# A change to a kernel

A Trainium2 kernel in Tile. Each change is traced through the code before it is run; then its result is given, and at the end why.

## The inputs

From the reference program:

~~~python
D_MODEL = 1024
BATCH = 1
SEQ = 256
DEPTH = 2
N_MIXERS = 2
HEAD_SIZE = 64
N_HEADS = D_MODEL // HEAD_SIZE
DECAY_LORA = 64
ICLR_LORA = 64
GATE_LORA = 160
GN_EPS = 64e-5
LRU_WIDTH = D_MODEL
LRU_BLOCK = 256
LRU_BLOCKS = LRU_WIDTH // LRU_BLOCK
CONV_WIDTH = 4
LRU_C = 8.0
D_FF = 7 * D_MODEL // 2
N_EXPERTS = 8
TOP_K = 2
NORM_EPS = 1e-6
N_RWKV = (DEPTH + 1) // 2
N_LRU = DEPTH // 2
N_DENSE = (DEPTH + 1) // 2
N_MOE = DEPTH // 2
kernel_name = 'hybrid_rwkv7_rglru_moe_adaln'
_drawn_inputs = setup_inputs
def setup_inputs(seed: int = 0) -> dict:
    key = jax.random.key(seed)
    counter = [0]
    def nxt():
        counter[0] += 1
        return jax.random.fold_in(key, counter[0])
    def nrm(shape, scale):
        return jax.random.normal(nxt(), shape, jnp.float32) * scale
    def unif(shape, lo, hi):
        return jax.random.uniform(nxt(), shape, jnp.float32, lo, hi)
    D, F, E, W = D_MODEL, D_FF, N_EXPERTS, LRU_WIDTH
    NR, NL, ND, NM = N_RWKV, N_LRU, N_DENSE, N_MOE
    u = unif((NL, W), 0.9, 0.999)
    a_base = u ** (1.0 / LRU_C)
    lam = jnp.log(a_base) - jnp.log1p(-a_base)
    return {
        'x': nrm((BATCH, SEQ, D), 1.0),
        'c': nrm((BATCH, D), 1.0),
        'ada_w': nrm((DEPTH, D, 6 * D), 0.1 * D ** -0.5),
        'ada_b': nrm((DEPTH, 6 * D), 0.01),
        'norm_g': 1.0 + nrm((DEPTH, 2, D), 0.05),
        'final_g': 1.0 + nrm((D,), 0.05),
        'rwkv_mu': unif((NR, 6, D), 0.0, 1.0),
        'rwkv_w_rkv': nrm((NR, 3, D, D), D ** -0.5),
        'rwkv_w_o': nrm((NR, D, D), D ** -0.5),
        'rwkv_w0': unif((NR, D), -6.0, -1.0),
        'rwkv_w1': nrm((NR, D, DECAY_LORA), 0.1 * D ** -0.5),
        'rwkv_w2': nrm((NR, DECAY_LORA, D), 0.1 * DECAY_LORA ** -0.5),
        'rwkv_a0': nrm((NR, D), 0.1),
        'rwkv_a1': nrm((NR, D, ICLR_LORA), D ** -0.5),
        'rwkv_a2': nrm((NR, ICLR_LORA, D), 0.1 * ICLR_LORA ** -0.5),
        'rwkv_g1': nrm((NR, D, GATE_LORA), D ** -0.5),
        'rwkv_g2': nrm((NR, GATE_LORA, D), GATE_LORA ** -0.5),
        'rwkv_k_k': 0.85 + nrm((NR, D), 0.05),
        'rwkv_k_a': 1.0 + nrm((NR, D), 0.05),
        'rwkv_r_k': nrm((NR, N_HEADS, HEAD_SIZE), 0.1),
        'rwkv_gn_w': 1.0 + nrm((NR, D), 0.05),
        'rwkv_gn_b': nrm((NR, D), 0.01),
        'lru_w_in': nrm((NL, D, 2 * W), D ** -0.5),
        'lru_conv_w': nrm((NL, CONV_WIDTH, W), CONV_WIDTH ** -0.5),
        'lru_conv_b': nrm((NL, W), 0.01),
        'lru_w_gates': nrm((NL, LRU_BLOCKS, LRU_BLOCK, 2 * LRU_BLOCK), LRU_BLOCK ** -0.5),
        'lru_b_gates': nrm((NL, LRU_BLOCKS, 2 * LRU_BLOCK), 0.01),
        'lru_lam': lam,
        'lru_w_out': nrm((NL, W, D), W ** -0.5),
        'ffn_w_gu': nrm((ND, D, 2 * F), D ** -0.5),
        'ffn_w_d': nrm((ND, F, D), F ** -0.5),
        'moe_w_router': nrm((NM, D, E), D ** -0.5),
        'moe_b_router': nrm((NM, E), 0.01),
        'moe_w_gu': nrm((NM, E, D, 2 * F), D ** -0.5),
        'moe_w_d': nrm((NM, E, F, D), F ** -0.5),
    }
def setup_inputs(seed=0):
    import zlib
    import numpy as np
    out = dict(_drawn_inputs(seed))
    spreads = {}
    factors = {'rwkv_w1': 8.0,
     'rwkv_w2': 8.0,
     'rwkv_gn_b': 2.911,
     'lru_b_gates': 24.279,
     'moe_b_router': 3.216}
    for name, (base, spread) in spreads.items():
        noise = np.random.default_rng([zlib.crc32(name.encode()), seed]).standard_normal(out[name].shape)
        drawn = base * np.exp(spread * noise) if base else spread * noise
        out[name] = __import__('jax').numpy.asarray(drawn.astype(out[name].dtype))
    for name, factor in factors.items():
        out[name] = (out[name] * factor).astype(out[name].dtype)
    return out
~~~

## The kernel

This version passes the check below. Parts that the changes do not touch are left out, as marked.

~~~python
import math
from contextlib import ExitStack
import concourse.bass as bass
import concourse.tile as tile
from concourse import mybir
F32 = mybir.dt.float32
F32R = mybir.dt.float32r
BF16 = mybir.dt.bfloat16
I32 = mybir.dt.int32
AF = mybir.ActivationFunctionType
ALU = mybir.AluOpType
AX = mybir.AxisListType
PSUM = bass.MemoryType.PSUM
P = 128
D = 1024
T = 256
KT = D // P
H = 16
# ... lines 19 to 22 left out
CAP = 128
KAPPA = math.exp(-0.5)
# ... lines 25 to 30 left out
VC = {n: 8 * i for i, n in enumerate(_VECS)}
# ... lines 32 to 43 left out
class Stream:
# ... lines 45 to 51 left out
    def add(self, ap, ncols, hook=None, whole=False, cut=False):
        o = 0
        while o < ncols:
            w = min(self.rcols, ncols - o)
            if hook is not None or whole:
                self.items.append(("hook" if hook else "whole", ap, o, w, hook))
            else:
                for q in range(0, w, self.pcols):
                    self.items.append(("cut" if cut else "piece", ap, o, w, q))
            o += w
# ... lines 62 to 66 left out
    def grow(self, pool, at=0):
# ... lines 68 to 79 left out
    def _emit(self, k):
        nc = self.nc
        kind, ap, o, w, x = self.items[k]
        if kind in ("hook", "whole"):
            rt = self.raw()
# ... lines 85 to 105 left out
    def next(self):
        while True:
            k = self.used
            self.used += 1
            seen = sum(1 for t in self.items[k + 1:self.emitted] if t[0] != "hook")
            while self.emitted < len(self.items) and (self.emitted <= k or seen < self.ahead):
                if self.emitted > k and self.items[self.emitted][0] != "hook":
                    seen += 1
                self._emit(self.emitted)
                self.emitted += 1
            r = self.out.pop(k)
            if r is not None:
                return r
class RawQueue:
    def __init__(self, nc, pool, bufs):
        self.nc, self.pool, self.bufs = nc, pool, bufs
        self.items, self.tiles, self.used = [], [], 0
    def add(self, ap):
        self.items.append(ap)
# ... lines 125 to 130 left out
    def next(self):
        self.load(self.used + self.bufs)
        self.used += 1
        return self.tiles[self.used - 1]
def overflow(tc, io, raw, mod, hh, hl, posm, msk, cmb, xt, gt2, iota, ident):
    nc = tc.nc
    V, S, TE = nc.vector, nc.scalar, nc.tensor
    with ExitStack() as ox:
        op = ox.enter_context(tc.tile_pool(name="ovf", bufs=1))
        pg = ox.enter_context(tc.tile_pool(name="psOv", bufs=1, space=PSUM))
# ... lines 141 to 200 left out
def kernel_body(tc, io, out, dbg=None):
    nc = tc.nc
    dbg = dbg or {}
    V, S, G, TE = nc.vector, nc.scalar, nc.gpsimd, nc.tensor
    def mm(o, l, r, start, stop):
        TE.matmul(o, l, r, start=start, stop=stop)
# ... lines 207 to 210 left out
    def dump(name, ap):
        if name in dbg:
            nc.sync.dma_start(dbg[name], ap)
    ctx = ExitStack()
    with ctx:
# ... lines 216 to 218 left out
        def vc(n, j):
            return vec[:, VC[n] + j:VC[n] + j + 1]
        ident = vec[:, VC["ident"]:VC["ident"] + P]
        cst = cp.tile([P, NCST], F32, name="cst")
        def cc(n, w):
            return cst[:, CC[n]:CC[n] + w]
        mask, tri, iota, smask = cc("mask", 256).rearrange("p (j t) -> p j t", j=2), cc("tri", 128), cc("iota", 128), cc("smask", 256)
        lt8 = cc("lt8", 64).rearrange("p (a b) -> p a b", a=8)
        ind = cc("ind", 256).rearrange("p (c h) -> p c h", c=8)
# ... lines 228 to 240 left out
        condr = cp.tile([P, D], F32, name="condr")
        mods = cp.tile([P, 12, 8], F32, name="mods")
        def mod(l, seg, ct=None):
            m = l * 6 + seg
            return mods[:, m, :] if ct is None else mods[:, m, ct:ct + 1]
        def ada_cols(rt, l, seg, c0, n, behind=None):
            dst = mod(l, seg)
            for z in range(n):
                src = rt[:, z * D:(z + 1) * D]
                ins = V.scalar_tensor_tensor(src, src, 1.0, condr, ALU.mult, ALU.mult, accum_out=dst[:, c0 + z:c0 + z + 1])
                if behind is not None:
                    order(tc, ins, behind[1])
            cs = slice(c0, c0 + n)
            col = lambda nm: vec[:, VC[nm] + c0:VC[nm] + c0 + n]
            V.scalar_tensor_tensor(dst[:, cs], dst[:, cs], 0.0 if seg in (0, 3) else 1.0, col(f"b{l}{seg}"), ALU.add, ALU.add)
            if seg in (1, 4):
                V.tensor_tensor(dst[:, cs], dst[:, cs], col(f"ng{l}{seg // 4}"), ALU.mult)
        def ada(st, l, seg):
            st.add(io["ada"][l, seg], KT * D, lambda rt, o, w: ada_cols(rt, l, seg, o // D, w // D, st.behind))
        def rows(cols, dst, pool, psp, ptag, nm, dtag="diag", dbufs=1, pbufs=None):
            for half in range(2):
                dg = pool.tile([P, 512], F32, tag=dtag, name=f"dg{nm}{half}", bufs=dbufs)
                V.tensor_tensor(dg.rearrange("p (a b) -> p a b", a=4), ident[:, None, :].broadcast_to([P, 4, P]),
                                cols[:, half * 4:half * 4 + 4, None].broadcast_to([P, 4, P]), ALU.mult)
                ps = psp.tile([P, 512], F32, tag=ptag, name=f"rw{nm}{half}", bufs=pbufs)
                mm(ps, ones, dg, True, True)
                S.copy(dst[:, half * 512:(half + 1) * 512], ps)
        def rstd(pool, src, junk, nm):
            ss = pool.tile([P, 1], F32, tag="ssq", name="ssq" + nm)
            S.activation(junk, src, AF.Square, accum_out=ss)
            S.activation(ss, ss, AF.Sqrt, bias=eps_n, scale=1.0 / D)
            V.reciprocal(ss, ss)
            return ss
        def rstd_halves(ssh):
            rs = ssh[:, 0:1]
            V.tensor_tensor(rs, rs, ssh[:, 1:2], ALU.add)
            S.activation(rs, rs, AF.Sqrt, bias=eps_n, scale=1.0 / D)
# ... lines 278 to 281 left out
        def add_half(pool, nm, i, n, ps, gtr, ssh, bufs=None):
            sl = slice(n * 512, (n + 1) * 512)
            tmp = pool.tile([P, 512], F32, tag="rtmp", name=f"rt{nm}{n}{i}", bufs=bufs)
            a = V.tensor_tensor(tmp, ps, gtr[:, sl], ALU.mult)
            V.tensor_tensor(xt[:, i, sl], xt[:, i, sl], tmp, ALU.add)
            return a, S.activation(tmp, xt[:, i, sl], AF.Square, accum_out=ssh[:, n:n + 1])
        def norm_t(pool, psp, ptag, nm, i, ssh):
            xn = pool.tile([P, D], F32, tag="xn", name=f"xn{nm}{i}")
            rs = rstd_halves(ssh)
            S.activation(xn[:, 0:512], xt[:, i, 0:512], AF.Copy, scale=rs)
            V.tensor_scalar(xn[:, 512:D], xt[:, i, 512:D], rs, None, ALU.mult)
            pss = []
            for c2 in range(2):
                ps = psp[c2].tile([P, 4, P], F32, tag=ptag[c2], name=f"ntp{nm}{i}{c2}")
                for q in range(4):
                    ct = c2 * 4 + q
                    TE.transpose(ps[:, q, :], xn[:, ct * P:(ct + 1) * P], ident)
                pss.append(ps)
            return pss
        def norm_m(pool, nm, i, pss, xh, xl, l, seg):
            tk = slice(i * P, (i + 1) * P)
            for c2, ps in enumerate(pss):
                h = [pool.tile([P, 2, P], F32, tag=f"hsp{z}", name=f"hsp{nm}{i}{c2}{z}", bufs=2) for z in range(2)]
                for z in range(2):
                    ct = c2 * 4 + 2 * z
                    V.tensor_scalar(h[0][:, z, :], ps[:, 2 * z, :], mod(l, seg + 1, ct), mod(l, seg, ct), ALU.mult, ALU.add)
                    S.activation(h[1][:, z, :], ps[:, 2 * z + 1, :], AF.Identity, bias=mod(l, seg, ct + 1),
                                 scale=mod(l, seg + 1, ct + 1))
                for z in range(2):
                    cs = slice(c2 * 4 + z, c2 * 4 + 4, 2)
                    a = S.copy(xh[:, cs, tk], h[z])
                    b = V.tensor_tensor(xl[:, cs, tk], h[z], xh[:, cs, tk].bitcast(F32), ALU.subtract)
            return a, b
        xpool = ctx.enter_context(tc.tile_pool(name="xp", bufs=1, side="right"))
        hp = ctx.enter_context(tc.tile_pool(name="xhl", bufs=1, side="right"))
        xt = xpool.tile([P, 2, D], F32, name="xt")
        wkr = ExitStack()
        raw = wkr.enter_context(tc.tile_pool(name="rawA", bufs=4, side="right"))
        psx = ExitStack()
# ... lines 321 to 326 stand in the diff
        pk = rk.enter_context(tc.tile_pool(name="wkk", bufs=2, side="right"))
        r3 = ExitStack()
        p3 = r3.enter_context(tc.tile_pool(name="wk3", bufs=1, side="right"))
        r4 = ExitStack()
        p4 = r4.enter_context(tc.tile_pool(name="wk4", bufs=1, side="right"))
        wk = ExitStack()
        pl = wk.enter_context(tc.tile_pool(name="wkl", bufs=1))
        q = RawQueue(nc, raw, 4)
        for z in range(4):
            q.add(io["ada"][0, 1, :, z * 2048:(z + 1) * 2048])
            q.add(io["ada"][0, 0, :, z * 2048:(z + 1) * 2048])
# ... lines 338 to 353 stand in the diff
            rt = q.next()
            ada_cols(rt, 0, seg, 2 * z, 2)
        nc.sync.dma_start(vec, io["vec"])
        nc.sync.dma_start(condr, io["c"].broadcast_to([P, D]))
        q.load(1)
        nc.sync.dma_start(xt, x_src)
        q.load(2)
        S.activation(condr, condr, AF.Silu)
        hT = p3.tile([P, KT, T + 1], F32, name="hT")
        xx = pmv.tile([P, KT, T], F32, name="xx")
        V.memset(hT[:, :, 0:1], 0.0)
        Lw = p4.tile([P, KT, 288], F32, name="Lw")
        nc.sync.dma_start(Lw, io["lora1"].rearrange("p (k n) -> p k n", k=KT))
        q.load(4)
        indT = p2.tile([32, KT, P], F32, name="indT", bufs=1)
        wa2 = pk.tile([P, D], F32, name="wa2", bufs=1)
        Lm = p4.tile([P, KT, 288], F32, name="Lm")
        for j, o, w in ((3, 0, 64), (4, 64, 64), (5, 128, 160)):
            m = VC[f"mu{j}"]
            G.tensor_tensor(Lm[:, :, o:o + w], Lw[:, :, o:o + w], vec[:, m:m + 8, None].broadcast_to([P, KT, w]), ALU.mult)
        hid = pk.tile([P, 2, T], F32, name="hid", bufs=1)
        G.memset(hid, 0.0)
        s2 = cp.tile([P, 8], F32, name="s2")
# ... lines 377 to 381 left out
        S.activation(z1, z1, AF.Exp, scale=-1.0)
# ... lines 383 to 394 left out
        bgh = vec[:, VC["bg"]:VC["bg"] + 16]
        V.tensor_scalar(bgh, bgh, 0.5, None, ALU.mult)
        xnT = []
        xn0 = [p4.tile([P, D], F32, name=f"xn0{i}") for i in range(2)]
        for i in range(2):
            rs = rstd(p4, xt[:, i, :], xn0[i], f"n0{i}")
            S.activation(xn0[i], xt[:, i, :], AF.Copy, scale=rs)
        for c2 in range(4):
            ps = pa.tile([P, 2, T], F32, tag=("kr", "y")[c2 % 2], name=f"ntp0{c2}")
            for z in range(2):
                ct = 2 * c2 + z
                for i in range(2):
                    TE.transpose(ps[:, z, i * P:(i + 1) * P], xn0[i][:, ct * P:(ct + 1) * P], ident)
            xnT.append(ps)
        kh = hp.tile([P, KT, T], F32R, tag="xh", name="kh")
        kl = hp.tile([P, KT, T], F32R, tag="xl", name="kl")
        def mixf(dst, j, ct):
            V.scalar_tensor_tensor(dst, xx[:, ct, :], vc(f"mu{j}", ct), hT[:, ct, 1:], ALU.mult, ALU.add)
        def mixsplit(j, nm, xh, xl, ct):
            tmp = pk.tile([P, T], F32, tag="mtmp", name=f"mt{nm}{ct}")
            mixf(tmp, j, ct)
            S.copy(xh[:, ct, :], tmp)
            V.tensor_tensor(xl[:, ct, :], tmp, xh[:, ct, :].bitcast(F32), ALU.subtract)
        lp = [pa.tile([P, 288], F32, tag="big", name=f"lp{i}") for i in range(2)]
        for z in range(4):
            ada_step(1, z)
            ada_step(0, z)
# ... lines 422 to 424 left out
            if z == 2:
                nc.sync.dma_start(indT, io["indT"].rearrange("h (c p) -> h c p", c=KT))
            for y in range(2):
                ct = 2 * z + y
                S.activation(hT[:, ct, 1:], xnT[z][:, y, :], AF.Identity, bias=mod(0, 0, ct), scale=mod(0, 1, ct))
                V.tensor_tensor(xx[:, ct, :], hT[:, ct, :T], hT[:, ct, 1:], ALU.subtract)
                mixsplit(1, "k", kh, kl, ct)
                for i in range(2):
                    mm(lp[i], hT[:, ct, 1 + i * P:1 + (i + 1) * P], Lw[:, ct, :], ct == 0, False)
                for i in range(2):
                    mm(lp[i], xx[:, ct, i * P:(i + 1) * P], Lm[:, ct, :], False, ct == KT - 1)
        dump("hT", hT)
        hs = [p4.tile([P, 288], F32, name=f"hs{i}") for i in range(2)]
        sg1 = pl.tile([P, T], F32, name="sg1")
        sg2 = pl.tile([32, T], F32, name="sg2")
        psw = pa.tile([P, T], F32, tag="tp", name="psw", bufs=1)
        psg = pa.tile([P, 2, T], F32, tag="ss", name="psg", bufs=1)
        for i in range(2):
            tk = slice(i * P, (i + 1) * P)
            S.copy(hs[i], lp[i])
            TE.transpose(psw[:, tk], hs[i][:, 0:P], ident)
            TE.transpose(psg[:, 0, tk], hs[i][:, P:2 * P], ident)
            TE.transpose(psg[0:32, 1, tk], hs[i][:, 2 * P:288], ident)
        S.activation(hid[0:64, 0, :], psw[0:64, :], AF.Tanh)
        S.copy(hid[64:128, 1, :], psw[64:128, :])
        S.activation(sg1, psg[:, 0, :], AF.Tanh, scale=0.5)
        S.activation(sg2, psg[0:32, 1, :], AF.Tanh, scale=0.5)
        V.tensor_scalar(sg1, sg1, 0.5, 0.5, ALU.mult, ALU.add)
        V.tensor_scalar(sg2, sg2, 0.5, 0.5, ALU.mult, ALU.add)
        hw0 = p2.tile([P, 4, 8], F32, name="hw0", bufs=1)
        V.tensor_scalar(hw0[:, 0, :], vec[:, VC["w0"]:VC["w0"] + 8], 0.5, None, ALU.mult)
        V.tensor_scalar(hw0[:, 1, :], vec[:, VC["a0"]:VC["a0"] + 8], 0.5, None, ALU.mult)
# ... lines 457 to 463 stand in the diff
        AR = pma.tile([P, KT, 2, 4, 64], F32, name="AR")
# ... lines 465 to 473 stand in the diff
        for c2 in range(4):
            ps = pa.tile([P, 2, T], F32, tag="kr", name=f"psk{c2}")
            rt = q.next()
            for z in range(2):
                ct = 2 * c2 + z
                wh = pk.tile([P, D], F32R, tag="wh", name=f"wkh{ct}")
                wl = pk.tile([P, D], F32R, tag="wl", name=f"wkl{ct}")
                src = rt[:, z * D:(z + 1) * D]
                S.copy(wh, src)
                V.tensor_tensor(wl, src, wh.bitcast(F32), ALU.subtract)
# ... lines 484 to 503 stand in the diff
        scl = pma.tile([P, KT, 4], F32, name="scl")
        for i in range(2):
            V.tensor_copy(scl[:, :, 2 * i:2 * i + 2], AR[:, :, i, 0:4:3, 63])
        rn = p2.tile([32, T], F32, name="rn", bufs=1)
# ... lines 508 to 514 stand in the diff
        BKt = pm.tile([P, KT, 4, 128], F32, name="BKt")
        MT = pm.tile([P, H, 4, 128], F32, name="MT")
# ... lines 517 to 607 stand in the diff
                rt = q.next()
                for kk in range(4):
# ... lines 610 to 619 stand in the diff
            ur = slice(64, 128) if par == 0 else slice(0, 64)
            for g in range(2):
# ... lines 622 to 652 stand in the diff
                V.tensor_copy(Xf[u0:u0 + 32, nh * 16:(nh + 1) * 16, 32:64], px[u0:u0 + 32])
        sv.close()
        mvx.close()
        yx = ExitStack()
        py_ = yx.enter_context(tc.tile_pool(name="yT", bufs=1, side="right"))
        yT = [py_.tile([P, KT, P], F32, name=f"yT{i}") for i in range(2)]
        ch = ExitStack()
        pc = ch.enter_context(tc.tile_pool(name="chp", bufs=2, side="right"))
        Sb = [[pc.tile([P, 4, 2, 64], F32, name=f"Sb{g}{z}", bufs=1) for z in range(2)] for g in range(2)]
        for g in range(2):
# ... lines 663 to 673 stand in the diff
            G.tensor_tensor(gv[:, i, :], gv[:, i, :], gn[:, 0:D], ALU.mult)
        Sc = [None, None]
        ys = {}
        def y_mm(c):
            par = c % 2
            tr = slice(64 * par, 64 * par + 64)
            for g in range(2):
# ... lines 681 to 687 stand in the diff
                else:
                    V.tensor_tensor(d, d, ps[tr], ALU.add)
        yn = {}
        def gnorm(i):
            b8 = lambda a: a[:, :, None].broadcast_to([P, 8, 64])
            for g in range(2):
                yc = ys[i, g]
                mu = pc.tile([P, 8], F32, tag="gmu", name=f"gmu{i}{g}")
                va = pc.tile([P, 8], F32, tag="gva", name=f"gva{i}{g}")
                y2 = pc.tile([P, 8, 64], F32, tag="y2", name=f"y2{i}{g}", bufs=1)
                V.tensor_reduce(mu, yc, AX.X, ALU.add)
                V.tensor_scalar(mu, mu, 1.0 / 64, None, ALU.mult)
                V.tensor_tensor(yc, yc, b8(mu), ALU.subtract)
                S.activation(y2, yc, AF.Square)
                V.tensor_reduce(va, y2, AX.X, ALU.add)
                S.activation(va, va, AF.Sqrt, bias=eps_g, scale=1.0 / 64)
                V.reciprocal(va, va)
                V.tensor_tensor(yc, yc, b8(va), ALU.mult)
                ycf = yc.rearrange("p h v -> p (h v)")
                cols = slice(g * 512, g * 512 + 512)
                V.tensor_tensor(ycf, ycf, gv[:, i, cols], ALU.mult)
                V.tensor_tensor(ycf, ycf, bg[:, i, cols], ALU.add)
                yn[i, g] = ycf
        def ytr(i):
            for g in range(2):
                pt = pa.tile([P, 4, P], F32, tag="big", name=f"ypt{i}{g}")
                for z in range(4):
                    TE.transpose(pt[:, z, :], yn[i, g][:, z * P:(z + 1) * P], ident)
                S.copy(yT[i][:, g * 4:g * 4 + 4, :], pt)
        for c in range(4):
            i, par = c // 2, c % 2
            ur, tr = (slice(64, 128), slice(0, 64))[::1 - 2 * par]
            pu0 = []
            for g in range(2):
                if par == 0:
                    ys[i, g] = pc.tile([P, 8, 64], F32, tag=f"ys{g}", name=f"ys{c}{g}")
                if c > 0:
                    sp = pa.tile([P, 8, 64], F32, tag="kr", name=f"as{c}{g}")
                    for m2 in range(4):
                        mm(sp[:, 2 * m2:2 * m2 + 2, :], pair(g * 4 + m2, c), Sc[g][:, m2, :, :], True, True)
                u0 = u0v[ur, i, g * 8:g * 8 + 8, :]
                if c > 0:
                    V.tensor_tensor(u0, u0, sp[ur], ALU.add)
                    S.copy(ys[i, g][tr], sp[tr])
                pu0.append(u0)
            if c > 0:
                y_mm(c - 1)
            if 0 < c < 3:
                for g in range(2):
                    for m in range(2):
                        pr = slice(64 * m, 64 * m + 64)
                        sb = scl[pr, g * 4:g * 4 + 4, c:c + 1].broadcast_to([64, 4, 64])
                        V.tensor_tensor(Sb[g][c % 2][pr, :, m, :], Sc[g][pr, :, m, :], sb, ALU.mult)
            for g in range(2):
                ps = pa.tile([P, 8, 64], F32, tag="big", name=f"v{c}{g}")
                for m in range(8):
# ... lines 744 to 759 stand in the diff
                    if c == 0:
                        (S.copy if m == 0 else V.tensor_copy)(Sn[pr, :, m, :], sps[pr])
# ... lines 762 to 769 stand in the diff
        wo = [q.next() for _ in range(4)]
        ytr(1)
        ch.close()
        pm_x.close()
        wk.close()
        rawB = ctx.enter_context(tc.tile_pool(name="rawB", bufs=5))
        spB = ctx.enter_context(tc.tile_pool(name="spB", bufs=4))
        st = Stream(tc, [rawB] * 5, [spB] * 4, 4096, 1024, 3)
        st.add(io["ffn_gu"][0], 4096)
        st.fill()
        xh = hp.tile([P, KT, T], F32R, tag="xh", name="fxh")
        xl = hp.tile([P, KT, T], F32R, tag="xl", name="fxl")
        op_ = yx.enter_context(tc.tile_pool(name="wop", bufs=2, side="right"))
        gtr = op_.tile([P, D], F32, name="gtr", bufs=1)
        rows(mod(0, 2), gtr, op_, pa, "kr", "g1")
        pss = []
        preload(AF.Sqrt)
        for i in range(2):
            for n in range(2):
                po = pa.tile([P, 512], F32, tag="y", name=f"po{n}{i}")
                for k in range(KT):
                    mm(po, yT[i][:, k, :], wo[2 * n + k // 4][:, (k % 4) * 512:(k % 4 + 1) * 512], k == 0, k == KT - 1)
                add_half(op_, "w", i, n, po, gtr, ssq[:, 1, i, :], 1)
            pss.append(norm_t(op_, (pa, pa), (("big", "big"), ("kr", "kr"))[i], "n1", i, ssq[:, 1, i, :]))
        for i in range(2):
            st.behind = norm_m(op_, "n1", i, pss[i], xh, xl, 0, 3)
        psx.close()
        yx.close()
        wkr.close()
        dump("x1", xt)
        if dbg.get("stop") == 1:
            return
        rw = ctx.enter_context(tc.tile_pool(name="rw", bufs=1, side="right"))
# ... lines 803 to 806 left out
        nc.sync.dma_start(br, io["b_router"].broadcast_to([P, E]))
        sx = ExitStack()
        spX = sx.enter_context(tc.tile_pool(name="spX", bufs=1, side="right"))
        st.parts([spX] + [spB] * 4, 4)
        fx = ExitStack()
        pf = fx.enter_context(tc.tile_pool(name="ffn", bufs=1))
        pb = fx.enter_context(tc.tile_pool(name="ffn2", bufs=2))
        pg = fx.enter_context(tc.tile_pool(name="psG", bufs=3, space=PSUM))
        pd = fx.enter_context(tc.tile_pool(name="psD", bufs=1, space=PSUM))
        gtr = pf.tile([P, D], F32, name="gtr2")
# ... lines 817 to 822 left out
        def ffn_gu(fb):
            ps = pg.tile([P, 2, T], F32, tag="g", name=f"fgu{fb}")
            for kh in range(2):
                wh, wl = st.next()
                for z in range(2):
                    for k4 in range(4):
                        k = kh * 4 + k4
                        o = k4 * 256 + z * P
                        mm3(ps[:, z, :], wh[:, o:o + P], wl[:, o:o + P], xh[:, k, :], xl[:, k, :],
# ... lines 832 to 834 left out
        for j in range(8):
# ... lines 836 to 839 left out
            if j > 0:
                ada(st, *segs[j - 1])
                st.add(io["ffn_d"][j - 1], 4096)
        hq = {}
        def ffn_act(fb, ps):
# ... lines 845 to 850 left out
            S.copy(hh, hm)
            V.tensor_tensor(hl, hm, hh.bitcast(F32), ALU.subtract)
            hq[fb] = (hh, hl)
        for j in range(8):
# ... lines 855 to 858 left out
            if 0 < j < 7:
                for q in range(4):
                    fb = 4 * (j - 1) + q
                    hh, hl = hq.pop(fb)
                    ffn_down(fb, hh, hl, st.next())
            if j == 4:
                rows(mod(0, 5), gtr, pb, pg, "g", "g2")
        V.tensor_tensor(wrs, wr, mod(1, 4)[:, :, None].broadcast_to([P, KT, E]), ALU.mult)
# ... lines 867 to 880 left out
        xh = hp.tile([P, KT, T], F32R, tag="xh", name="lxh")
        xl = hp.tile([P, KT, T], F32R, tag="xl", name="lxl")
        for i in range(2):
            tk = slice(i * P, (i + 1) * P)
            for n in range(2):
# ... lines 886 to 889 left out
                sq = add_half(pb, "f", i, n, acc[2 * i + n], gtr, ssq[:, 2, i, :])[1]
# ... lines 891 to 903 left out
        rp = rx.enter_context(tc.tile_pool(name="rt", bufs=1, side="right"))
        lx = ExitStack()
        pf = lx.enter_context(tc.tile_pool(name="lru", bufs=1))
        pb = lx.enter_context(tc.tile_pool(name="lru2", bufs=2))
        lpx = ExitStack()
        pg = lpx.enter_context(tc.tile_pool(name="psL", bufs=4, space=PSUM))
        po_ = lpx.enter_context(tc.tile_pool(name="psLo", bufs=1, space=PSUM))
# ... lines 911 to 930 left out
        for c2 in range(4):
# ... lines 932 to 938 left out
        rt = st.next()
        for n in range(4):
            cs = slice(2 * n, 2 * n + 2)
# ... lines 942 to 961 left out
        for n in range(4):
            cs = slice(2 * n, 2 * n + 2)
# ... lines 964 to 973 left out
        for c2 in range(4):
            ps = lin("g", c2)
            cs = slice(2 * c2, 2 * c2 + 2)
# ... lines 977 to 1001 left out
        hh = hp.tile([P, 2, D], F32R, tag="xh", name="mhh")
        hl = hp.tile([P, 2, D], F32R, tag="xl", name="mhl")
# ... lines 1004 to 1032 left out
        for i in range(2):
            sq = finish(i, 0, pg, "g")[1]
# ... lines 1035 to 1047 left out
        for i in range(2):
            for q in range(2):
                lo_mm(i, 1, 2 + q, last[q])
            tmp, sq = finish(i, 1, *((pg, "g"), (po_, "o00"))[i])
# ... lines 1052 to 1122 left out
        px = ctx.enter_context(ExitStack())
# ... lines 1124 to 1167 left out
        def gu_half(e, ps):
            xs = xg[e // 2]
            for q in range(4):
                wh, wl = st.next()
                for kk in range(2):
                    k = 2 * q + kk
                    cs = slice((e % 2) * CAP, (e % 2) * CAP + CAP)
# ... lines 1175 to 1284 left out
    io = {}
# ... lines 1286 to 1305 left out
    for ct in range(8):
# ... lines 1307 to 1356 left out
    io = {n: nc.dram_tensor(n, a.shape, mybir.dt.from_np(a.dtype), kind="ExternalInput").ap() for n, a in arrays.items()}
# ... lines 1358 to 1362 left out
~~~

## The check

Each version is built for the chip and then run in the instruction-level simulator with its race detector on. The run must end, and the outputs must be finite and agree with the reference within bounds. A version can fail by a data race, a semaphore race, a deadlock, NaN or inf, wrong values, a read of memory that it has not written, or a refusal by the build. The simulator fills memory that was never written with NaN and refuses most reads of bytes that still belong to an earlier tile. Tile gives a tile its slot at its first write; tiles of one tag take their slots in the order in which the code first writes them, while other ready work may be reordered; a deadlock over slots is found when the kernel is built. The race detector takes semaphore waits and drains, with what follows from them, as order. Queue order serves between TensorE's matmuls and transposes, except in the row-tile case below; on another engine it does not order a compute instruction's write after an earlier compute instruction's read, whatever the distance. It also counts as data races, when nothing orders them, two engines on one PSUM bank and 32-partition quadrant, reads included; two matmuls from different row tiles of one tiling mode into one bank and quadrant; and two Pool instructions in which different Q7 cores both read or both write the same 16 partitions, the cores being counted from each operand's start partition. A wait on an engine's compute instruction covers its earlier compute instructions. Most reads of SBUF or PSUM bytes last written under another tensor's name are refused, padding included.

## Change 1, to the kernel above

~~~diff
--- before.py
+++ after.py
@@ -321,6 +321,8 @@
         pa = psx.enter_context(tc.tile_pool(name="psA", bufs=2, space=PSUM))
         mvx = ExitStack()
         pmv = mvx.enter_context(tc.tile_pool(name="wkv", bufs=1, side="right"))
+        sv = ExitStack()
+        psv = sv.enter_context(tc.tile_pool(name="slv", bufs=1, side="right"))
         r2 = ExitStack()
         p2 = r2.enter_context(tc.tile_pool(name="wk2", bufs=2, side="right"))
         rk = ExitStack()
@@ -338,16 +340,15 @@
         for z in range(4):
             q.add(io["w_k"][:, z * 2048:(z + 1) * 2048])
             q.add(io["ada"][0, 2, :, z * 2048:(z + 1) * 2048])
-        for z in range(5):
-            if z < 4:
-                q.add(io["w_r"][:, z * 2048:(z + 1) * 2048])
-            if z > 0:
-                for seg in (3, 4):
-                    q.add(io["ada"][0, seg, :, (z - 1) * 2048:z * 2048])
+        for z in range(4):
+            q.add(io["w_r"][:, z * 2048:(z + 1) * 2048])
         for z in range(4):
             q.add(io["w_v"][:, z * 2048:(z + 1) * 2048])
         q.add(io["lora_g2"])
         q.add(io["gn"].rearrange("r d -> (r d)")[None, :].broadcast_to([P, 2 * D]))
+        for seg in (3, 4):
+            for z in range(4):
+                q.add(io["ada"][0, seg, :, z * 2048:(z + 1) * 2048])
         for z in range(4):
             q.add(io["w_o"][:, z * 2048:(z + 1) * 2048])
         def ada_step(seg, z):
@@ -457,7 +458,7 @@
         V.tensor_scalar(hw0[:, 2, :], vec[:, VC["k_a"]:VC["k_a"] + 8], 0.5, None, ALU.mult)
         V.tensor_scalar(hw0[:, 3, :], vec[:, VC["k_a"]:VC["k_a"] + 8], -0.5, 1.0, ALU.mult, ALU.add)
         r4.close()
-        rm = p2.tile([P, KT, T], F32, name="rm", bufs=1)
+        rm = psv.tile([P, KT, T], F32, tag="s0", name="rm")
         vm = xx
         pm_x = ExitStack()
         pma = pm_x.enter_context(tc.tile_pool(name="wka", bufs=1))
@@ -465,9 +466,9 @@
         def pair(ct, c, p0=0, p1=P):
             x = 2 * (c % 2)
             return AR[p0:p1, ct, c // 2, x:x + 2, :].rearrange("p x t -> p (x t)")
-        kT = p2.tile([P, KT, T], F32, name="kT", bufs=1)
-        Ei = p2.tile([P, KT, T], F32, name="Ei", bufs=1)
-        th = p2.tile([P, KT, T], F32, name="th", bufs=1)
+        kk0 = psv.tile([P, KT, T], F32, tag="s1", name="kk0")
+        kp = p2.tile([P, KT, T], F32, name="kp", bufs=1)
+        BKa = p2.tile([P, KT, 2, 4, 64], F32, name="BKa", bufs=1)
         ss = pa.tile([32, T], F32, tag="ss", name="ss", bufs=1)
         c4 = lambda ap: ap.rearrange("p (c t) -> p c t", c=4)
         ij = lambda ap: ap.rearrange("p (i j t) -> p i j t", i=2, j=2)
@@ -484,20 +485,28 @@
                 for k in range(KT):
                     mm3(ps[:, z, :], wh[:, k * P:(k + 1) * P], wl[:, k * P:(k + 1) * P], kh[:, k, :], kl[:, k, :],
                         k == 0, k == KT - 1)
-                S.copy(kT[:, ct, :], ps[:, z, :])
+                S.activation(kk0[:, ct, :], ps[:, z, :], AF.Copy, scale=vc("k_k", ct))
                 sq = pk.tile([P, T], F32, tag="sq", name=f"sq{ct}")
-                S.activation(sq, kT[:, ct, :], AF.Square, scale=vc("k_k", ct))
+                S.activation(sq, kk0[:, ct, :], AF.Square)
                 mm(ss, ind[:, ct, :], sq, ct == 0, ct == KT - 1)
                 pwa = pa.tile([P, 2, T], F32, tag="y", name=f"pwa{ct}")
                 mm(pwa.rearrange("p a t -> p (a t)"), wa2[:, ct * P:(ct + 1) * P], hid.rearrange("p a t -> p (a t)"), True, True)
                 sg = pk.tile([P, T], F32, tag="sg", name=f"sg{ct}")
                 S.activation(sg, pwa[:, 0, :], AF.Tanh, bias=hw0[:, 0, ct:ct + 1], scale=0.5)
-                S.activation(th[:, ct, :], pwa[:, 1, :], AF.Tanh, bias=hw0[:, 1, ct:ct + 1], scale=0.5)
+                th = pk.tile([P, T], F32, tag="th", name=f"th{ct}")
+                S.activation(th, pwa[:, 1, :], AF.Tanh, bias=hw0[:, 1, ct:ct + 1], scale=0.5)
                 V.tensor_scalar(sg, sg, 0.5, 0.5, ALU.mult, ALU.add)
                 cs = pk.tile([P, T], F32, tag="cs", name=f"cs{ct}")
                 V.tensor_tensor_scan(cs, smask, sg, 0.0, ALU.mult, ALU.add)
                 S.activation(AR[:, ct, :, 0:4:3, :], ij(cs), AF.Exp, scale=-KAPPA)
-                S.activation(Ei[:, ct, :], cs, AF.Exp, scale=KAPPA)
+                Ei = pk.tile([P, T], F32, tag="Ei", name=f"Ei{ct}")
+                S.activation(Ei, cs, AF.Exp, scale=KAPPA)
+                S.activation(kp[:, ct, :], th, AF.Identity, scale=hw0[:, 2, ct:ct + 1], bias=hw0[:, 3, ct:ct + 1])
+                V.tensor_tensor(kp[:, ct, :], kp[:, ct, :], ps[:, z, :], ALU.mult)
+                V.tensor_tensor(BKa[:, ct, :, 0:4:3, :], ij(kp[:, ct, :]), ij(Ei), ALU.mult)
+                V.scalar_tensor_tensor(BKa[:, ct, :, 1:3, :].rearrange("p i x t -> p i (x t)"),
+                                       th.rearrange("p (i a) -> p i a", i=2), 1.0, Ei.rearrange("p (i a) -> p i a", i=2), ALU.add, ALU.mult)
+                S.activation(kp[:, ct, :], kp[:, ct, :], AF.Copy, scale=vc("r_k", ct))
                 mixf(rm[:, ct, :], 0, ct)
                 mixf(vm[:, ct, :], 2, ct)
             ada_step(2, c2)
@@ -508,7 +517,6 @@
         V.tensor_scalar(rn, ss, 1e-24, None, ALU.max)
         S.activation(rn, rn, AF.Sqrt)
         V.reciprocal(rn, rn)
-        dump("kT", kT)
         r3.close()
         rk.close()
         pm = pm_x.enter_context(tc.tile_pool(name="wkm", bufs=1))
@@ -517,91 +525,117 @@
         bons = p2.tile([32, T], F32, name="bons", bufs=1)
         bonT = pm.tile([P, 2, H], F32, name="bonT")
         bon = pa.tile([32, T], F32, tag="ss", name="bon", bufs=1)
-        psr = {}
-        def r_mm(c2):
-            psr[c2] = pa.tile([P, 2, T], F32, tag="kr", name=f"psr{c2}")
-            rt = q.next()
+        mask2 = cc("mask", 256)
+        KO, RO = (64, 0), (0, 64)
+        def two(tl, c2, x):
+            return tl[:, 2 * c2:2 * c2 + 2, :, x, :].rearrange("p a i x t -> p (a i) x t")
+        f2 = lambda ap: ap.rearrange("p a (i x t) -> p (a i) x t", i=2, x=2)
+        psr, rts = {}, {}
+        def r_mm(ct):
+            c2, z = divmod(ct, 2)
+            if z == 0:
+                psr[c2] = pa.tile([P, 2, T], F32, tag="kr", name=f"psr{c2}")
+                rts[c2] = q.next()
+            for k in range(KT):
+                mm(psr[c2][:, z, :], rts[c2][:, z * D + k * P:z * D + (k + 1) * P], rm[:, k, :], k == 0, k == KT - 1)
+        def r_out(c2):
+            V.tensor_tensor(two(AR, c2, slice(0, 4, 3)), f2(psr[c2]), two(AR, c2, slice(0, 4, 3)), ALU.mult)
+            kc = kp[:, 2 * c2:2 * c2 + 2, :]
+            V.tensor_tensor(kc, psr[c2], kc, ALU.mult)
+            for ct in (2 * c2, 2 * c2 + 1):
+                mm(bon, ind[:, ct, :], kp[:, ct, :], ct == 0, ct == KT - 1)
+        def bkc(ct, c, p0=0, p1=P):
+            return BKa[p0:p1, ct, c // 2, 2 * (c % 2):2 * (c % 2) + 2, :].rearrange("p j t -> p (j t)")
+        rnbs = {}
+        def rnb_mm(c2):
+            rnbs[c2] = pa.tile([P, 2, T], F32, tag="y", name=f"rnb{c2}")
             for z in range(2):
-                ct = 2 * c2 + z
-                for k in range(KT):
-                    mm(psr[c2][:, z, :], rt[:, z * D + k * P:z * D + (k + 1) * P], rm[:, k, :], k == 0, k == KT - 1)
-        def bkc(BK, c, p0=0, p1=P):
-            return BK[p0:p1, c // 2, 2 * (c % 2):2 * (c % 2) + 2, :].rearrange("p j t -> p (j t)")
-        r_mm(0)
+                mm(rnbs[c2][:, z, :], indT[:, 2 * c2 + z, :], rn, True, True)
+        def kk_out(c2):
+            kkn = p2.tile([P, 2, T], F32, tag="kkn", name=f"kkn{c2}")
+            V.tensor_tensor(kkn, kk0[:, 2 * c2:2 * c2 + 2, :], rnbs[c2], ALU.mult)
+            kv = f2(kkn)
+            S.copy(two(AR, c2, slice(1, 3))[:, :, :, 0], kv[:, :, :, 0])
+            V.tensor_tensor(two(AR, c2, slice(1, 3))[:, :, :, 1:64], kv[:, :, :, 1:64],
+                            two(AR, c2, slice(0, 4, 3))[:, :, :, 0:63], ALU.mult)
+            bv = two(BKa, c2, slice(1, 3)).rearrange("p a x t -> p a (x t)")
+            V.scalar_tensor_tensor(bv, bv, -0.5, kv.rearrange("p a x t -> p a (x t)"), ALU.mult, ALU.mult)
+        def prod(ct, ko, between=None):
+            ps = pa.tile([P, 2, 2, 2, 64], F32, tag="big", name=f"psa{ct}{ko}")
+            for h in range(2):
+                for c in range(4):
+                    i, par = divmod(c, 2)
+                    pr = slice(64 * h, 64 * h + 64)
+                    mm(ps[:, h, i, par, :], bkc(ct, c, 64 * h, 64 * h + 64), AR[pr, ct, i, (3 * par, 1 + par)[ko], :], True, True)
+            x = slice(1, 3) if ko else slice(0, 4, 3)
+            m4 = mask2.rearrange("p (x t) -> p x t", x=4)[:, x, :]
+            for h in range(2):
+                V.tensor_tensor(MT[:, 2 * ct + h].rearrange("p (i j) (x t) -> p i (j x) t", i=2, x=2)[:, :, x, :], ps[:, h],
+                                m4[:, None, :, :].broadcast_to([P, 2, 2, 64]), ALU.mult)
+                if between is not None and h == 0:
+                    between(1)
+        def keys(ct):
+            for c in range(4):
+                S.activation(bkc(ct, c), bkc(ct, c), AF.Copy, scale=scl[:, ct, c:c + 1])
+            pst = pa.tile([P, 4, P], F32, tag="tp", name=f"pst{ct}", bufs=1)
+            for c in range(4):
+                TE.transpose(pst[:, c, :], bkc(ct, c), ident)
+            S.copy(BKt[:, ct, :, :], pst)
+        rnb_mm(0)
+        rnb_mm(1)
+        kk_out(0)
+        kk_out(1)
         for c2 in range(4):
-            if c2 < 3:
-                r_mm(c2 + 1)
-            for z in range(2):
-                ct = 2 * c2 + z
-                r_ps = psr[c2][:, z, :]
-                kp = p2.tile([P, T], F32, tag="kp", name=f"kp{ct}")
-                S.activation(kp, th[:, ct, :], AF.Identity, scale=hw0[:, 2, ct:ct + 1], bias=hw0[:, 3, ct:ct + 1])
-                V.tensor_tensor(kp, kp, kT[:, ct, :], ALU.mult)
-                rnb = pa.tile([P, T], F32, tag="y", name=f"rnb{ct}")
-                mm(rnb, indT[:, ct, :], rn, True, True)
-                kkn = p2.tile([P, T], F32, tag="kkn", name=f"kkn{ct}")
-                V.scalar_tensor_tensor(kkn, kT[:, ct, :], vc("k_k", ct), rnb, ALU.mult, ALU.mult)
-                bb = p2.tile([P, T], F32, tag="bb", name=f"bb{ct}")
-                V.scalar_tensor_tensor(bb, th[:, ct, :], 1.0, kkn, ALU.add, ALU.mult)
-                S.copy(AR[:, ct, :, 1:3, 0], ij(kkn)[:, :, :, 0])
-                V.tensor_tensor(AR[:, ct, :, 1:3, 1:64], ij(kkn)[:, :, :, 1:64], AR[:, ct, :, 0:4:3, 0:63], ALU.mult)
-                BK = p2.tile([P, 2, 4, 64], F32, tag="BK", name=f"BK{ct}")
-                V.scalar_tensor_tensor(BK[:, :, 1:3, :], ij(bb), -0.5, ij(Ei[:, ct, :]), ALU.mult, ALU.mult)
-                V.tensor_tensor(BK[:, :, 0:4:3, :], ij(kp), ij(Ei[:, ct, :]), ALU.mult)
-                d = AR[:, ct, :, 0:4:3, :]
-                V.tensor_tensor(d, ij(r_ps), d, ALU.mult)
-                rkb = p2.tile([P, T], F32, tag="rkb", name=f"rkb{ct}")
-                V.scalar_tensor_tensor(rkb, r_ps, vc("r_k", ct), kp, ALU.mult, ALU.mult)
-                mm(bon, ind[:, ct, :], rkb, ct == 0, ct == KT - 1)
-                for h in range(2):
-                    p0 = 64 * h
-                    psa = pa.tile([P, 4, P], F32, tag="big", name=f"psa{ct}{h}")
-                    for c in range(4):
-                        mm(psa[:, c, :], bkc(BK, c, p0, p0 + 64), pair(ct, c, p0, p0 + 64), True, True)
-                    V.tensor_tensor(MT[:, 2 * ct + h, :, :].rearrange("p (i j) t -> p i j t", i=2),
-                                    psa.rearrange("p (i j) t -> p i j t", i=2),
-                                    mask[:, None, :, :].broadcast_to([P, 2, 2, P]), ALU.mult)
-                for c in range(4):
-                    S.activation(bkc(BK, c), bkc(BK, c), AF.Copy, scale=scl[:, ct, c:c + 1])
-                pst = pa.tile([P, 4, P], F32, tag="tp", name=f"pst{ct}", bufs=1)
-                for c in range(4):
-                    TE.transpose(pst[:, c, :], bkc(BK, c), ident)
-                S.copy(BKt[:, ct, :, :], pst)
-            ada_step(3, c2)
-            ada_step(4, c2)
-        S.copy(bons, bon)
-        for i in range(2):
-            ps = pa.tile([P, 32], F32, tag="tp", name=f"psb{i}", bufs=1)
-            TE.transpose(ps, bons[:, i * P:(i + 1) * P], ident[0:32, 0:32])
-            S.copy(bonT[:, i, :], ps[:, 0:H])
-        r2.close()
-        px_ = pm_x.enter_context(tc.tile_pool(name="wkx", bufs=1))
-        Xf = px_.tile([P, 32, 64], F32, name="Xf")
-        UV = px_.tile([P, 4, H, 64], F32, name="UV")
-        gv = px_.tile([P, 2, D], F32, name="gv")
-        G.memset(Xf, 0.0)
-        KO, RO = (64, 0), (0, 64)
-        for c in range(4):
-            G.memset(UV[64:128, c, :, :] if c % 2 == 0 else UV[0:64, c, :, :], 0.0)
-        sv = ExitStack()
-        psv = sv.enter_context(tc.tile_pool(name="slv", bufs=1, side="right"))
-        Tw = psv.tile([P, 32, 32], F32, name="Tw")
-        tm = psv.tile([P, 1024], F32, name="tm")
-        T1 = psv.tile([P, 32, 32], F32, name="T1")
-        Xd = psv.tile([P, 32, 32], F32, name="Xd")
+            r_mm(c2)
+            prod(2 * c2, 1)
+            prod(2 * c2 + 1, 1)
+            if c2 < 2:
+                rnb_mm(c2 + 2)
+                kk_out(c2 + 2)
+            if c2 % 2 == 1:
+                r_out(c2 // 2)
+        s0 = psv.tile([P, 2, 32, 32], F32, tag="s0", name="s0")
+        s1 = psv.tile([P, 2, 32, 32], F32, tag="s1", name="s1")
+        Tw, T1, Xd = s1[:, 0], s0[:, 0], s0[:, 1]
+        tm = s1[:, 1].rearrange("p a b -> p (a b)")
         for q4 in range(4):
             par, blk, r0 = 1 - q4 // 2, q4 % 2, 32 * q4
             src = MT[r0:r0 + 32, :, par::2, KO[par] + blk * 32:KO[par] + blk * 32 + 32].rearrange("p h c t -> p t h c")
             V.transpose(Tw[r0:r0 + 32, :, :], src)
         V.memset(Tw.rearrange("p a b -> p (a b)")[:, 0:1024:33], 1.0)
-        for s in range(1, 31):
-            n = 31 - s
-            tv = tm[:, 0:n * s].rearrange("p (a b) -> p a b", a=n)
-            V.tensor_tensor(tv, Tw[:, s + 1:32, s:s + 1].broadcast_to([P, n, s]),
-                            Tw[:, s:s + 1, 0:s].broadcast_to([P, n, s]), ALU.mult)
-            V.tensor_tensor(Tw[:, s + 1:32, 0:s], Tw[:, s + 1:32, 0:s], tv, ALU.add)
-        V.transpose(T1.rearrange("p n j -> p j n"), Tw.rearrange("p t j -> p j t"))
-        V.transpose(Xd.rearrange("p n t -> p t n"), Tw)
+        def substitute():
+            for s in range(1, 31):
+                n = 31 - s
+                tv = tm[:, 0:n * s].rearrange("p (a b) -> p a b", a=n)
+                V.tensor_tensor(tv, Tw[:, s + 1:32, s:s + 1].broadcast_to([P, n, s]),
+                                Tw[:, s:s + 1, 0:s].broadcast_to([P, n, s]), ALU.mult)
+                V.tensor_tensor(Tw[:, s + 1:32, 0:s], Tw[:, s + 1:32, 0:s], tv, ALU.add)
+                yield
+        sub = substitute()
+        def steps_of(n):
+            for _ in range(n):
+                next(sub, None)
+        UVt = [hp.tile([P, 2, H, 64], F32, tag=t, name=f"UV{t}") for t in ("xh", "xl")]
+        UV = lambda c: UVt[c // 2][:, c % 2]
+        for c in range(4):
+            G.memset(UV(c)[64:128] if c % 2 == 0 else UV(c)[0:64], 0.0)
+        def rest(*cts):
+            for ct in cts:
+                prod(ct, 0, steps_of)
+                steps_of(1)
+            for ct in cts:
+                keys(ct)
+        r_mm(4)
+        rest(0, 1)
+        r_mm(5)
+        rest(2, 3)
+        r_out(2)
+        r_mm(6)
+        rest(4, 5)
+        r_mm(7)
+        steps_of(2)
+        r_out(3)
+        steps_of(2)
         for n in range(2):
             pv = [pa.tile([P, 512], F32, tag=("kr", "y")[i], name=f"psv{i}{n}") for i in range(2)]
             for half in range(2):
@@ -610,10 +644,26 @@
                     k = 4 * half + kk
                     for i in range(2):
                         mm(pv[i], vm[:, k, i * P:(i + 1) * P], rt[:, kk * 512:(kk + 1) * 512], k == 0, k == KT - 1)
+                if n == 0 and half == 0:
+                    rest(6, 7)
+                    S.copy(bons, bon)
+                    for i in range(2):
+                        ps = pa.tile([P, 32], F32, tag="tp", name=f"psb{i}", bufs=1)
+                        TE.transpose(ps, bons[:, i * P:(i + 1) * P], ident[0:32, 0:32])
+                        S.copy(bonT[:, i, :], ps[:, 0:H])
+                steps_of(4)
             for i in range(2):
                 v8 = pv[i].rearrange("p (h v) -> p h v", h=8)
-                S.copy(UV[0:64, 2 * i, n * 8:(n + 1) * 8, :], v8[0:64])
-                S.copy(UV[64:128, 2 * i + 1, n * 8:(n + 1) * 8, :], v8[64:128])
+                S.copy(UV(2 * i)[0:64, n * 8:(n + 1) * 8, :], v8[0:64])
+                S.copy(UV(2 * i + 1)[64:128, n * 8:(n + 1) * 8, :], v8[64:128])
+        steps_of(30)
+        r2.close()
+        V.transpose(T1.rearrange("p n j -> p j n"), Tw.rearrange("p t j -> p j t"))
+        V.transpose(Xd.rearrange("p n t -> p t n"), Tw)
+        px_ = pm_x.enter_context(tc.tile_pool(name="wkx", bufs=1))
+        Xf = px_.tile([P, 32, 64], F32, name="Xf")
+        gv = px_.tile([P, 2, D], F32, name="gv")
+        G.memset(Xf, 0.0)
         u0v = px_.tile([P, 2, H, 64], F32, name="u0v")
         for c in range(4):
             i, par = c // 2, c % 2
@@ -622,31 +672,25 @@
                 ps = pa.tile([P, 8, 64], F32, tag="y", name=f"u{c}{g}")
                 for m in range(8):
                     h = g * 8 + m
-                    mm(ps[ur, m, :], MT[:, h, c, KO[par]:KO[par] + 64], UV[:, c, h, :], True, True)
+                    mm(ps[ur, m, :], MT[:, h, c, KO[par]:KO[par] + 64], UV(c)[:, h, :], True, True)
                 S.copy(u0v[ur, i, g * 8:g * 8 + 8, :], ps[ur])
-        G2 = q.next()
-        for i in range(2):
-            for n in range(2):
-                ps = pa.tile([P, 512], F32, tag="kr", name=f"psgv{i}{n}")
-                mm(ps, sg1[:, i * P:(i + 1) * P], G2[:, n * 512:(n + 1) * 512], True, False)
-                mm(ps, sg2[:, i * P:(i + 1) * P], G2[0:32, 1024 + n * 512:1024 + (n + 1) * 512], False, True)
-                S.copy(gv[:, i, n * 512:(n + 1) * 512], ps)
-        Q = psv.tile([P, 32, 32], F32, name="Q")
+        Q = px_.tile([P, 32, 32], F32, name="Q")
         for nh in range(2):
             for par in range(2):
                 u0 = 64 * (1 - par)
-                pq = pa.tile([P, 16, 32], F32, tag="big", name=f"pq{par}{nh}")
+                pq = pa.tile([P, 16, 32], F32, tag=("big", "kr")[par], name=f"pq{par}{nh}")
                 for m in range(16):
                     n = nh * 16 + m
                     mm(pq[u0 + 32:u0 + 64, m, :], MT[u0:u0 + 32, n // 2, 2 * (n % 2) + par, KO[par] + 32:KO[par] + 64],
                        T1[u0:u0 + 32, n, :], True, True)
                 V.tensor_copy(Q[u0 + 32:u0 + 64, nh * 16:(nh + 1) * 16, :], pq[u0 + 32:u0 + 64])
+        for nh in range(2):
             for q4 in (2, 3, 0, 1):
                 r0, blk, nn = 32 * q4, q4 % 2, slice(nh * 16, nh * 16 + 16)
                 S.copy(Xf[r0:r0 + 32, nn, blk * 32:blk * 32 + 32], Xd[r0:r0 + 32, nn, :])
             for par in range(2):
                 u0 = 64 * (1 - par)
-                px = pa.tile([P, 16, 32], F32, tag="big", name=f"px{par}{nh}")
+                px = pa.tile([P, 16, 32], F32, tag=("big", "kr")[par], name=f"px{par}{nh}")
                 for m in range(16):
                     n = nh * 16 + m
                     mm(px[u0:u0 + 32, m, :], Q[u0 + 32:u0 + 64, n, :], Xd[u0 + 32:u0 + 64, n, :], True, True)
@@ -663,11 +707,17 @@
             for z in range(2):
                 G.memset(Sb[g][z], 0.0)
         bg = pc.tile([P, 2, D], F32, name="bg", bufs=1)
+        G2 = q.next()
         gn = q.next()
-        for i in range(2):
+        def gate(i):
+            for n in range(2):
+                ps = pa.tile([P, 512], F32, tag="y", name=f"psgv{i}{n}")
+                mm(ps, sg1[:, i * P:(i + 1) * P], G2[:, n * 512:(n + 1) * 512], True, False)
+                mm(ps, sg2[:, i * P:(i + 1) * P], G2[0:32, 1024 + n * 512:1024 + (n + 1) * 512], False, True)
+                S.copy(gv[:, i, n * 512:(n + 1) * 512], ps)
             for pp in range(2):
                 pr = slice(64 * pp, 64 * pp + 64)
-                G.tensor_tensor(bg[pr, i, :].rearrange("p (h v) -> p h v", h=H), UV[pr, 2 * i + pp, :, :],
+                G.tensor_tensor(bg[pr, i, :].rearrange("p (h v) -> p h v", h=H), UV(2 * i + pp)[pr],
                                 bonT[pr, i, :, None].broadcast_to([64, H, 64]), ALU.mult)
             G.tensor_tensor(bg[:, i, :], bg[:, i, :], gn[:, D:2 * D], ALU.add)
             G.tensor_tensor(bg[:, i, :], bg[:, i, :], gv[:, i, :], ALU.mult)
@@ -681,7 +731,7 @@
                 ps = pa.tile([P, 8, 64], F32, tag="y", name=f"y{c}{g}")
                 for m in range(8):
                     h = g * 8 + m
-                    mm(ps[tr, m, :], MT[:, h, c, RO[par]:RO[par] + 64], UV[:, c, h, :], True, True)
+                    mm(ps[tr, m, :], MT[:, h, c, RO[par]:RO[par] + 64], UV(c)[:, h, :], True, True)
                 d = ys[c // 2, g][tr]
                 if c == 0:
                     S.copy(d, ps[tr])
@@ -744,16 +794,16 @@
                     mm(ps[ur, m, :], Xf[ur, 2 * (g * 8 + m) + i, :], pu0[g][:, m, :], True, True)
                 h8 = slice(g * 8, g * 8 + 8)
                 if g == 0:
-                    S.copy(UV[ur, c, h8, :], ps[ur])
+                    S.copy(UV(c)[ur, h8, :], ps[ur])
                 else:
-                    V.tensor_copy(UV[ur, c, h8, :], ps[ur])
+                    V.tensor_copy(UV(c)[ur, h8, :], ps[ur])
             for g in range(2):
                 if c == 3:
                     continue
                 sps = pa.tile([P, 4, 64], F32, tag=("ss", "tp")[g], name=f"s{c}{g}", bufs=1)
                 for m in range(8):
                     ct, p0 = g * 4 + m // 2, 64 * (m % 2)
-                    mm(sps[p0:p0 + 64, m // 2, :], BKt[:, ct, c, p0:p0 + 64], UV[:, c, g * 8 + m, :], True, True)
+                    mm(sps[p0:p0 + 64, m // 2, :], BKt[:, ct, c, p0:p0 + 64], UV(c)[:, g * 8 + m, :], True, True)
                 Sn = Sb[g][c % 2]
                 for m in range(2):
                     pr = slice(64 * m, 64 * m + 64)
@@ -762,8 +812,13 @@
                     else:
                         V.tensor_tensor(Sn[pr, :, m, :], sps[pr], Sn[pr, :, m, :], ALU.add)
                 Sc[g] = Sn
+            if c < 2:
+                gate(c)
             if c == 2:
                 gnorm(0)
+        for seg in (3, 4):
+            for z in range(4):
+                ada_step(seg, z)
         y_mm(3)
         ytr(0)
         gnorm(1)
~~~

### Trace

1. Hunks in order.
 - Pool `slv` (tags s0, s1) opens below `wk2`; the `q` list moves the eight ada 3/4 tiles behind `gn`.
 - `rm` and `kk0` go into slots s0 and s1; `kp` and `BKa` replace `kT`, `Ei` and `th` as whole tensors.
 - The k loop builds `kp`, both halves of `BKa`, and small `th`/`Ei` tiles.
 - `dump("kT")` goes.
 - The r loop becomes `r_mm`, `r_out`, `rnb_mm`, `kk_out`, `prod`, `keys`, with PSUM tags kr, y, big, tp, ss.
 - `Tw`, `tm`, `T1`, `Xd` become views of s1/s0; the substitution becomes a generator; `UV` becomes two tiles in tags xh/xl of `hp`.
 - The v loop takes `rest(6, 7)` and the bonus; `r2.close()` and `wkx` move later.
 - `Q` moves to `wkx`; `pq`/`px` use big or kr by parity.
 - The gate work becomes `gate(c)` in the chunk loop; the ada 3/4 steps follow that loop.

2. Queue order. The consumption is w_r four times (`rts[c2] = q.next()` at ct 0, 2, 4, 6), w_v four times, G2, gn, eight ada steps, four w_o. The added list is w_r 4, w_v 4, lora_g2, gn, seg 3 four times, seg 4 four times, w_o 4. These agree. With four raw slots, G2 and gn stay held until `gate(1)`, and nothing between calls `q.next()`; no cycle appears.

3. Pool stack and bytes. The right side closes r4, r3, rk, r2, sv, mvx, the reverse of opening. `wk2` loses `rm`, `kT`, `Ei`, `th` (32 KiB) and about 12 KiB of rotating tiles, and gains `kp` 8 KiB, `BKa` 8*2*4*64*4 = 16 KiB and `kkn` 2*2 KiB; `slv` holds 16 KiB. That is 44 against 44. `wkk` grows by two tags of two 1 KiB tiles, 4 KiB. The total rests on left-out constants, so it cannot be formed.

4. Slots s0 and s1. Is `s1` written while `kk0` is still needed? The last reader of `kk0` is `kk_out(3)`, called in trip c2 = 1; the first write of `s1` is `V.transpose(Tw[...])` after the loop. `s0` is first written by `V.transpose(T1...)` after `steps_of(30)`, while the last read of `rm` is `r_mm(7)`, before the v loop. Both releases precede the takeover in code order.

5. `UV` in xh/xl. `[P, 2, 16, 64]` F32 is 8192 bytes, equal to `kh`'s 8*256*4. `kh` and `kl` are last read in the k loop. `UV(0)[64:128]` is zeroed by G and `[0:64]` filled by S, likewise mirrored for odd c, so each `UV(c)` is written under its own name before a K=128 matmul reads it.

6. Data order in `AR`. `kk_out` needs the decays in slots 0 and 3, which `r_out` overwrites. `kk_out(0)` and `(1)` run before the loop, `kk_out(2)` in trip 0, `kk_out(3)` in trip 1 ahead of `r_out(0)`; `r_out(1)` is in trip 3. `scl` was copied earlier. `prod(ct, 0)` needs the r part: `rest(0,1)` and `rest(2,3)` follow `r_out(0)`/`r_out(1)`, `rest(4,5)` follows `r_out(2)`, `rest(6,7)` follows `r_out(3)`. `keys` scales `BKa` only after both products of its ct. No stale value arises.

7. Indices of `prod`. With ko = 1 the rhs is slot 1 for par 0 and 2 for par 1, the kk slots. The `MT` view `(j x)` gives index 1 = par 0, columns 64 on, and index 2 = par 1, columns 0 on, which match KO = (64, 0). With ko = 0, indices 0 and 3 match RO = (0, 64). The mask view of four 64-column pieces has the same order. Shapes `[P,2,2,64]` agree on all three operands.

8. The PSUM tile of `prod`. `ps = pa.tile([P, 2, 2, 2, 64], F32, tag="big")` is 512 fp32 per partition, 2048 bytes: exactly one bank. The writes are `mm(ps[:, h, i, par, :], bkc(ct, c, 64 * h, 64 * h + 64), AR[pr, ct, i, ...])` with `pr = slice(64 * h, 64 * h + 64)`.
 - First trip, ct = 0, ko = 1, h = 0: four matmuls with K = 64 from partitions 0-63, M = 128, columns 0-255.
 - Then h = 1: four with K = 64 from partitions 64-127, M = 128, columns 256-511 of the same bank.
 Do these come from different row tiles? The Trainium skill's TensorE page takes the row position from where lhsT and rhs start in SBUF: 0 for h = 0, 64 for h = 1. Both have 64 rows and the full 128 output columns, so one tiling mode, two row tiles, all four quadrants.

9. Is there an order between them? The removed code allocated `psa{ct}{h}` inside the h loop, one bank per head half. Here no instruction stands between the fourth h = 0 matmul and the first h = 1 matmul; the V reads of `ps[:, h]` come after all eight. `between(1)` only drives V work, after the h = 0 mask multiply. Both halves have the same input tensors, made ready by the same `kk_out` or `r_out`, so no wait separates them. The Trainium skill's PSUM page says different row tiles may not access one bank at once and software must synchronise them; disjoint columns do not help, since its measured collision is per bank × quadrant. Tile gives two TensorE instructions queue order only, and the check excepts row tiles from queue order. The suspicion stands, for every ct and both ko values.

10. Other row-sliced matmuls. `pq` and `px` use one u0 per tile, and alternate tags by parity, so each bank sees one row tile. `ps[ur, ...]` with `Xf[ur, ...]` keeps one `ur` per tile. `u{c}{g}`, `y{c}{g}` and `sps` use K = 128. In `gate`, sg1 is K = 128 and sg2 K = 32, two modes. These stay clean.

11. PSUM tags. kr holds psr0, psr1, then psr2 after `r_out(0)` and psr3 after `r_out(1)`; `pv[0]` follows `r_out(2)`. y holds rnb0, rnb1, then rnb2 after `kk_out(0)`. `bon` and `psb` keep ss and tp. No slot cycle is seen.

12. Weighing. Order of data, names, slots and queue hold as traced. The fault is the shared bank of step 8: it involves the first `prod(0, 1)`, does not depend on the schedule's timing, and is a form the race detector reports. Values would otherwise look right. The forecast is a data race on PSUM between row tiles 0 and 64.

Verdict before the run: it fails with a data race (chance of passing: 6 in 100).

### Result

The version failed with a data race.

~~~text
PsumBankConflict: PSUM bank conflict (core 0): PE WRITE(psa01_833) and the earlier PE WRITE(psa01_833) both use PSUM bank 4, partitions 0-31, and nothing orders them: the earlier instruction is PE instruction #287 and engine PE is only synchronized with PE instructions through #278. PSUM collision: two Tensor Engine matmuls from different row tiles (stationary operands at SBUF partitions 0 and 64, tiling mode 64x128) write the same PSUM bank quadrant (partitions 0-127 and 0-127) without ordering. The PE array runs different row tiles of one tiling mode concurrently; on trn2 this is NRT error 1004 (PSUM_COLLISION) at 4 or more fp32 columns per matmul and silently wrong sums at 1-2 columns.
Prior Instruction I-837 :  PE Matmult out=[dt.float32@psa01_833_set+192:[[512, 128], [1, 64]]] in=[dt.float32@AR_344_set+384:[[4096, 64], [1, 64]], dt.float32@BKa_347_set+384:[[4096, 64], [1, 128]]] start_tensor_calc=True stop_tensor_calc=True tile_size=(64, 128) tile_position=(0, 0) 
Current Instruction I-838 :  PE Matmult out=[dt.float32@psa01_833_set+256:[[512, 128], [1, 64]]] in=[dt.float32@AR_344_set+262208:[[4096, 64], [1, 64]], dt.float32@BKa_347_set+262144:[[4096, 64], [1, 128]]] start_tensor_calc=True stop_tensor_calc=True tile_size=(64, 128) tile_position=(64, 0) 
~~~

## Trying a fix

Steps 8 and 9 found this: psa01_833 is the ct = 0, ko = 1 tile, and I-837 and I-838 are its last h = 0 and first h = 1 matmuls, row tiles 0 and 64 in bank 4. Each head half needs its own PSUM tile.

~~~diff
--- before.py
+++ after.py
@@ -562,14 +562,14 @@
             V.scalar_tensor_tensor(bv, bv, -0.5, kv.rearrange("p a x t -> p a (x t)"), ALU.mult, ALU.mult)
         def prod(ct, ko, between=None):
-            ps = pa.tile([P, 2, 2, 2, 64], F32, tag="big", name=f"psa{ct}{ko}")
+            ps = [pa.tile([P, 2, 2, 64], F32, tag="big", name=f"psa{ct}{ko}{h}") for h in range(2)]
             for h in range(2):
                 for c in range(4):
                     i, par = divmod(c, 2)
                     pr = slice(64 * h, 64 * h + 64)
-                    mm(ps[:, h, i, par, :], bkc(ct, c, 64 * h, 64 * h + 64), AR[pr, ct, i, (3 * par, 1 + par)[ko], :], True, True)
+                    mm(ps[h][:, i, par, :], bkc(ct, c, 64 * h, 64 * h + 64), AR[pr, ct, i, (3 * par, 1 + par)[ko], :], True, True)
             x = slice(1, 3) if ko else slice(0, 4, 3)
             m4 = mask2.rearrange("p (x t) -> p x t", x=4)[:, x, :]
             for h in range(2):
-                V.tensor_tensor(MT[:, 2 * ct + h].rearrange("p (i j) (x t) -> p i (j x) t", i=2, x=2)[:, :, x, :], ps[:, h],
+                V.tensor_tensor(MT[:, 2 * ct + h].rearrange("p (i j) (x t) -> p i (j x) t", i=2, x=2)[:, :, x, :], ps[h],
                                 m4[:, None, :, :].broadcast_to([P, 2, 2, 64]), ALU.mult)
                 if between is not None and h == 0:
~~~

The two live tiles take the two big slots, so row tiles 0 and 64 write different banks. A later product reuses a slot only after the Vector mask multiply, which waited for the matmuls. PSUM size is unchanged, since each slot is a bank anyway. Both slots now serve one product, but each release needs only its own multiply, so no cycle is seen. The main risk is a later fault that the stop at I-838 hid. Chance of passing: 84 in 100.

The patched version passed the check.

The run confirms that with one tile per head half the conflict is gone and nothing behind it fails; the patched version was not run on a chip. The patch cures the fault and adds no wait between the halves. It gives up room in `big`: one product now fills both slots, where two products could be in flight. Moving both the allocation and the mask multiply inside the matmul `h` loop, as the removed code did, should also serve; no run tested that.

## Why change 1 failed

The deciding rule stands in the check and on the Trainium skill's PSUM page: two row tiles of one tiling mode may not write one bank and quadrant unordered, and queue order does not serve between them. Before the change, a separate `psa{ct}{h}` tile for each half kept them in different banks. A chip would be harmed: each matmul writes 64 fp32 columns, and that page measured the error at 4 or more.

The trace in hindsight. The forecast was right, and steps 8 and 9 decided it.

Step 10 is false where it says "each bank sees one row tile". `pq` with par 0 contracts from u0 = 64 and `px` with par 0 from u0 + 32 = 96, both in tag `big`; par 1 gives 0 and 32 in `kr`. One row tile per tile holds, and reuse waits for the `tensor_copy` that reads the old tile.

Step 3 left the space total open because constants are left out; the failing version was already built and simulated, which settles that it fits. The patched version's pass bears out the weighing of step 12 on data order, names, slots and queue.

To carry over. When a change merges PSUM tiles that were separate per head half, check the start partition of each matmul's operands: K = 64 slices at 0 and 64 are different row tiles, and where both, in one tiling mode, write one bank and quadrant they need a wait or an explicit drain, even for disjoint columns; in separate banks they need none.
